# A change to a kernel

A Trainium2 kernel in Tile. Each change is traced through the code before it is run; then its result is given, and at the end why.

## The inputs

From the reference program:

~~~python
D_MODEL = 1024
BATCH = 1
SEQ = 2048
DEPTH = 1
BRANCH_WIDTH = D_MODEL // 2
N_BRANCH = 3
LN_EPS = 1e-5
RW_HEAD_DIM = 64
RW_HEADS = BRANCH_WIDTH // RW_HEAD_DIM
RW_DECAY_RANK = 64
RW_ICLR_RANK = 64
RW_GN_EPS = 64e-5
M2_HEAD_DIM = 64
M2_HEADS = BRANCH_WIDTH // M2_HEAD_DIM
M2_GROUPS = 2
M2_STATE = 128
M2_CONV = 4
M2_CHUNK = 128
M2_EPS = 1e-5
GLA_HEADS = 4
GLA_KEY_DIM = BRANCH_WIDTH // 2
GLA_VAL_DIM = BRANCH_WIDTH
GLA_GATE_RANK = 16
GLA_GATE_TAU = 16.0
GLA_CHUNK = 64
GLA_EPS = 1e-5
DEEPNORM_ALPHA = (2.0 * DEPTH) ** 0.25
DEEPNORM_BETA = (8.0 * DEPTH) ** -0.25
RW_SHIFT_WIDTH = 3 * BRANCH_WIDTH + RW_DECAY_RANK + RW_ICLR_RANK
M2_XBC_WIDTH = BRANCH_WIDTH + 2 * M2_GROUPS * M2_STATE
IN_SIZES = (RW_SHIFT_WIDTH, BRANCH_WIDTH,
            M2_XBC_WIDTH, M2_HEADS, BRANCH_WIDTH,
            GLA_KEY_DIM, GLA_KEY_DIM, GLA_VAL_DIM, GLA_GATE_RANK, BRANCH_WIDTH,
            N_BRANCH * D_MODEL)
IN_WIDTH = sum(IN_SIZES)
~~~

The reference program's inputs, by name, type and shape:

~~~text
x: float32 [1, 2048, 1024]
c: float32 [1, 1024]
ada_w: float32 [1, 1024, 3072]
ada_b: float32 [1, 3072]
w_in: float32 [1, 1024, 8344]
rw_mu: float32 [1, 1664]
rw_w0: float32 [1, 512]
rw_w_up: float32 [1, 64, 512]
rw_a0: float32 [1, 512]
rw_a_up: float32 [1, 64, 512]
rw_k_k: float32 [1, 512]
rw_k_a: float32 [1, 512]
rw_r_k: float32 [1, 8, 64]
rw_ln_g: float32 [1, 512]
rw_ln_b: float32 [1, 512]
m2_conv_w: float32 [1, 4, 1024]
m2_conv_b: float32 [1, 1024]
m2_dt_bias: float32 [1, 8]
m2_a_log: float32 [1, 8]
m2_d_skip: float32 [1, 8]
m2_norm_w: float32 [1, 512]
gla_gk_up: float32 [1, 16, 256]
gla_gk_b: float32 [1, 256]
gla_norm_w: float32 [1, 128]
w_branch: float32 [1, 3, 512, 1024]
w_out: float32 [1, 1024, 1024]
post_g: float32 [1, 1024]
post_b: float32 [1, 1024]
~~~

## The kernel

This version passes the check below. Parts that the changes do not touch are left out, as marked.

~~~python
from contextlib import contextmanager
import numpy as np
import concourse.bass as bass
from concourse import mybir
F32 = mybir.dt.float32
F32R = mybir.dt.float32r
U32 = mybir.dt.uint32
AF = mybir.ActivationFunctionType
ALU = mybir.AluOpType
PSUM = bass.MemoryType.PSUM
P = 128
SEQ = 2048
D = 1024
T = 512
NQ = SEQ // T
KD = D // P
ALPHA = 2.0 ** 0.25
CH = 64
NCH = T // CH
NU = 2
RW_C = float(np.exp(-0.5))
_V = {}
_n = 0
for _name, _cnt in (("mu", 13), ("w0", 4), ("a0", 4), ("k_k", 4), ("k_a", 4), ("r_k", 4),
                    ("ln_g", 4), ("ln_b", 4), ("cw", 32), ("cb", 8), ("dtb", 1), ("alog", 1),
                    ("dskip", 4), ("m2nw", 4), ("gkb", 2), ("glanw", 1), ("adab", 16), ("c", 8)):
    _V[_name] = _n
    _n += _cnt
NVEC = _n
_C = {}
_n = 0
for _name, _cnt in (("ident", P), ("gmask", P), ("causal", P), ("bones", P), ("one", 1),
                    ("eps5", 1), ("epsgn", 1), ("epskk", 1), ("expkk", 1), ("m24", 1),
                    ("scan64", T), ("scan128", T), ("ones", P)):
    _C[_name] = _n
    _n += _cnt
NCON = _n
def consts():
    a = np.zeros((P, NCON), np.float32)
    def put(name, v):
        v = np.asarray(v, np.float32)
        a[:, _C[name]:_C[name] + v.shape[1]] = v
    i = np.arange(P)
    put("ident", np.eye(P))
    src, dst = i[:, None] % 64, i[None, :] % 64
    put("gmask", np.where(i[None, :] < 64, src < dst, src <= dst))
    put("causal", i[:, None] <= i[None, :])
    put("bones", i[:, None] // 64 == i[None, :] // 64)
    put("one", np.ones((P, 1)))
    put("ones", np.ones((P, P)))
    t = np.arange(T)
    put("scan64", np.broadcast_to(t % CH != 0, (P, T)))
    put("scan128", np.broadcast_to(t % P != 0, (P, T)))
    put("eps5", np.full((P, 1), 1e-5))
    put("epsgn", np.full((P, 1), 64e-5))
    put("epskk", np.full((P, 1), 1e-24 * 65536.0))
    put("expkk", np.full((P, 1), 0.5 * np.log(65536.0)))
# ... lines 58 to 62 left out
SBUF_TAGS = {
    "wr": (K2, 4), "wh": (K2, 4), "wl": (K2, 4), "hTh": (K2, KD), "hTl": (K2, KD),
    "ar": (K4, 4), "bk": (K4, 4), "A": (K4, 8), "Tt": (K4, 2), "iN": (K4, 1), "iU": (K4, 1), "ld": (K4, 1),
    "v": (K2, 4), "k": (K2, 2), "y": (K2, 2), "G": (520, 1),
    "r": (K2, 1), "d": (K2, 1), "GI": (K2, 1), "ta": (K2, 1), "sq": (K2, 1), "kn": (K2, 1), "th": (K2, 1),
    "wm": (K2, 1), "sgo": (K2, 1), "p2": (K2, 1), "iX": (256, 1), "ysq": (K2, 1),
    "cA": (K2, 1), "cB": (K2, 1), "wn": (K2, 1), "SV": (K2, 2), "bt": (256, 2), "st": (K2, 2), "hs": (128, 6),
}
PSUM_TAGS = {"mm": 2, "pA": 1, "pB": 1, "pC": 1, "pD": 2, "pE": 1}
DECAY, MIX, INV, POST, LATE, NEXT, STATS = 100, -100, 200, 200, 300, 80, 40
def sb(g, tag, shape, dt=F32):
    n, bufs = SBUF_TAGS[tag]
    size = 1
    for x in shape[1:]:
        size *= x
    assert size <= n, (tag, shape)
    t = g.sp.tile([P, n], dt, name=tag, tag=tag, bufs=bufs)[0:shape[0], 0:size]
    if len(shape) == 3:
        t = t.rearrange("p (a b) -> p a b", a=shape[1])
    elif len(shape) == 4:
        t = t.rearrange("p (a b c) -> p a b c", a=shape[1], b=shape[2])
    return t
def small(g, tag, shape, bufs=2):
    return g.sp.tile(list(shape), F32, name=tag, tag=tag, bufs=bufs)
def pt(g, tag, shape=(P, T)):
    t = g.pp.tile([P, T], F32, name=tag, tag=tag, bufs=PSUM_TAGS[tag])
    size = 1
    for x in shape[1:]:
        size *= x
    t = t[0:shape[0], 0:size]
    if len(shape) == 3:
        t = t.rearrange("p (a b) -> p a b", a=shape[1])
    elif len(shape) == 4:
        t = t.rearrange("p (a b c) -> p a b c", a=shape[1], b=shape[2])
    return t
@contextmanager
def later(g, n):
    with g.tc.high_priority(-n):
        yield
TILES = {}
_cols = []
def _tile(key, parts):
    TILES[key] = len(_cols)
    _cols.append(parts)
# ... lines 107 to 125 left out
NTILE = len(_cols)
def build(tc, A, out, dbg=None, nq=NQ, phases=("m", "r", "o")):
    nc = tc.nc
    g = Ctx()
    g.tc, g.nc, g.A, g.nq = tc, nc, A, nq
    dbg = dbg or {}
    dram = tc.dram_tile
    g.y_dram = [dbg[f"y{b}"] if f"y{b}" in dbg else dram([512, SEQ], F32, name=f"yd{b}") for b in range(3)]
    g.h_dram = dbg["h"] if "h" in dbg else dram([D, SEQ], F32, name="hd")
    g.acs_dram = dram([NQ, 8, T], F32, name="acsd")
    g.gate_dram = dram([1, D], F32, name="gated")
    g.gates_dram = dram([NQ, 24, P, T], F32, name="gatesd")
    with tc.tile_pool(name="base", bufs=1) as base, tc.tile_pool(name="sp", bufs=1) as sp, \
            tc.tile_pool(name="pp", bufs=1, space=PSUM) as pp:
        g.base, g.sp, g.pp = base, sp, pp
        vec = base.tile([P, NVEC], F32, name="vec")
        nc.sync.dma_start(vec, A["vec"])
        cs = base.tile([P, _C["scan64"]], F32, name="cs")
        nc.sync.dma_start(cs, A["con"][:, :_C["scan64"]])
        g.scan = base.tile([P, T], F32, name="scan")
        g.vec = vec
        g.v = lambda name, i=0: vec[:, _V[name] + i:_V[name] + i + 1]
        g.c = lambda name, n=1: cs[:, _C[name]:_C[name] + n]
        g.ident = g.c("ident", P)
        g.cmask = base.tile([P, P], U32, name="cmask")
        nc.vector.tensor_scalar(g.cmask, g.c("causal", P), 0.5, None, ALU.is_gt)
        g.ones = base.tile([P, P], F32R, name="onesr")
        ones = sb(g, "th", [P, P])
        nc.sync.dma_start(ones, A["con"][:, _C["ones"]:_C["ones"] + P])
        nc.scalar.copy(g.ones, ones)
        g.shift = base.tile([P, KD], F32, name="shift")
        g.scale1 = base.tile([P, KD], F32, name="scale1")
        g.csil = base.tile([P, KD], F32, name="csil")
        srcs = []
        g.planned, g.gated = [0] * NQ, [0] * NQ
        if "m" in phases:
            srcs += m_weights(g, nq)
        if "r" in phases:
            srcs += r_weights(g, nq)
        if "o" in phases:
            srcs += o_weights(g, nq)
        g.W = Weights(g, srcs, 3)
        g.early = None
        g.early_o = "o" in phases
        if "m" in phases:
            g.x0 = norm_x(g, 0)
        ada(g)
        if "m" in phases:
            phase_m(g, nq)
        if "r" in phases:
            phase_r(g, nq)
        if "o" in phases:
            phase_o(g, out, nq)
def ada_tile(g, k, n, tag):
    w = sb(g, tag, [P, D])
    g.nc.sync.dma_start(w, g.A["ada_w"].rearrange("(k p) n -> k p n", p=P)[k][:, n * D:(n + 1) * D])
    return w
def ada_sum(g, k, w, acc):
    c = g.csil[:, k:k + 1]
    if k == 0:
        g.nc.vector.tensor_scalar(acc, w, c, None, ALU.mult)
    else:
        g.nc.vector.scalar_tensor_tensor(acc, w, c, acc, ALU.mult, ALU.add)
def ada(g):
    nc = g.nc
    cv = g.vec[:, _V["c"]:_V["c"] + KD]
    th = small(g, "adath", [P, KD], 1)
    nc.scalar.activation(th, cv, AF.Tanh, scale=0.5)
    nc.vector.scalar_tensor_tensor(g.csil, th, 1.0, cv, ALU.add, ALU.mult)
    nc.vector.tensor_scalar(g.csil, g.csil, 0.5, None, ALU.mult)
    ab = g.vec[:, _V["adab"]:_V["adab"] + 16]
    acc = sb(g, "ar", [P, D])
    rows = [pt(g, tag, [1, T]) for tag in ("pB", "pC")]
    for k in range(KD):
        w = ada_tile(g, k, 0, "A")
        for i in range(2):
            nc.tensor.matmul(rows[i], g.csil[:, k:k + 1], w[:, i * T:(i + 1) * T], start=k == 0, stop=k == KD - 1)
        ada_sum(g, k, ada_tile(g, k, 1, "bk"), acc)
    row = sb(g, "ar", [1, D])
    for i in range(2):
        nc.scalar.copy(row[:, i * T:(i + 1) * T], rows[i])
    col = pt(g, "pD", [P, 2, KD])
    for i in range(KD):
        nc.tensor.matmul(col[:, 0, i:i + 1], row[:, i * P:(i + 1) * P], g.c("one")[0:1], start=True, stop=True)
    nc.vector.tensor_tensor(g.shift, col[:, 0], ab[:, 0:8], ALU.add)
    for i in range(KD):
        nc.tensor.matmul(col[:, 1, i:i + 1], acc[:, i * P:(i + 1) * P], g.c("one"), start=True, stop=True)
    nc.vector.scalar_tensor_tensor(g.scale1, col[:, 1], 1.0, ab[:, 8:16], ALU.add, ALU.add)
def ada_gate(g):
    nc = g.nc
    acc = sb(g, "iU", [P, D])
    for k in range(KD):
        ada_sum(g, k, ada_tile(g, k, 2, "A"), acc)
    gb = sb(g, "ld", [1, D])
    nc.sync.dma_start(gb, g.A["adabg"][None, :])
    for n in range(2):
        ns = slice(n * 512, (n + 1) * 512)
        ps = pt(g, "pB", [1, 512])
        nc.tensor.matmul(ps, g.c("one"), acc[:, ns], start=True, stop=True)
        nc.vector.scalar_tensor_tensor(gb[:, ns], ps, 1.0, gb[:, ns], ALU.add, ALU.add)
    nc.sync.dma_start(g.gate_dram, gb)
class Weights:
    def __init__(self, g, srcs, ahead):
        self.g, self.ahead = g, ahead
        self.srcs = [s[:, i:i + 512] for s in srcs for i in range(0, s.shape[1], 512)]
        self.i = 0
        self.ready = []
    def _fetch(self):
        g, nc = self.g, self.g.nc
        src = self.srcs[self.i]
        self.i += 1
        n = src.shape[1]
        hi, lo = sb(g, "wh", [P, n], F32R), sb(g, "wl", [P, n], F32R)
        load_split(g, src, hi, lo, "wr")
        self.ready.append((hi, lo))
    def fetch(self):
        while self.i < len(self.srcs) and len(self.ready) <= self.ahead:
            self._fetch()
    def next(self):
        self.fetch()
        return self.ready.pop(0)
def wtile(g, key):
    return g.A["w_in"][TILES[key]]
def proj(g, ps, hT):
    nc = g.nc
    hh, hl = hT
    for k in range(KD):
        if k % 4 == 0:
            wh, wl = g.W.next()
        a, b = (w[:, k % 4 * P:(k % 4 + 1) * P] for w in (wh, wl))
        nc.tensor.matmul(ps, a, hh[k], start=k == 0, stop=False)
        nc.tensor.matmul(ps, a, hl[k], start=False, stop=False)
        nc.tensor.matmul(ps, b, hh[k], start=False, stop=k == KD - 1)
def split2(g, src, hi, lo):
    g.nc.scalar.copy(hi, src)
    g.nc.vector.tensor_tensor(lo, src, hi, ALU.subtract)
def colsum(g, ps, x, tags, start, stop):
    hi, lo = (sb(g, tag, [P, T], F32R) for tag in tags)
    split2(g, x, hi, lo)
    g.nc.tensor.matmul(ps, g.ones, hi, start=start, stop=False)
    g.nc.tensor.matmul(ps, g.ones, lo, start=False, stop=stop)
def load_split(g, src, hi, lo, stage):
    raw = sb(g, stage, [P, src.shape[1]])
    g.nc.sync.dma_start(raw, src)
    split2(g, raw, hi, lo)
def load_hT(g, q, stage=("wr",)):
    hh, hl = [], []
    for k in range(KD):
        a, b = sb(g, "hTh", [P, T], F32R), sb(g, "hTl", [P, T], F32R)
        load_split(g, g.h_dram[k * P:(k + 1) * P, q * T:(q + 1) * T], a, b,
                   stage[k % len(stage)])
        hh.append(a)
        hl.append(b)
    return hh, hl
def norm_x(g, q):
    nc = g.nc
    xn = []
    for tb in range(T // P):
        x = sb(g, "A", [P, D])
        nc.sync.dma_start(x, g.A["x"][q * T + tb * P:q * T + (tb + 1) * P, :])
        st = small(g, "lnst", [P, 2, 6])
        for i in range(2):
            nc.vector.bn_stats(st[:, i], x[:, i * 512:(i + 1) * 512])
        mv = small(g, "lnmv", [P, 2])
        nc.vector.bn_aggr(mv, st)
        rs = small(g, "lnrs", [P, 2])
        nc.scalar.activation(rs[:, 0:1], mv[:, 1:2], AF.Ln, bias=g.c("eps5"))
        nc.scalar.activation(rs[:, 1:2], rs[:, 0:1], AF.Exp, scale=-0.5)
        nc.vector.tensor_scalar(x, x, mv[:, 0:1], rs[:, 1:2], ALU.subtract, ALU.mult)
        xn.append(x)
    return xn
def norm_hT(g, q, xn):
    nc = g.nc
    hh, hl = [], []
    for k in range(KD):
        p = pt(g, ("pA", "pE")[k % 2])
        for tb in range(T // P):
            nc.tensor.transpose(p[:, tb * P:(tb + 1) * P], xn[tb][:, k * P:(k + 1) * P], g.ident)
        h = sb(g, "k", [P, T])
        nc.scalar.activation(h, p, AF.Identity, scale=g.scale1[:, k:k + 1], bias=g.shift[:, k:k + 1])
        nc.sync.dma_start(g.h_dram[k * P:(k + 1) * P, q * T:(q + 1) * T], h)
        a, b = sb(g, "hTh", [P, T], F32R), sb(g, "hTl", [P, T], F32R)
# ... lines 308 to 311 left out
def mproj(g, hT):
    ps = pt(g, "mm")
    proj(g, ps, hT)
    return ps
# ... lines 316 to 324 left out
        for hp in range(2):
# ... lines 326 to 331 left out
def phase_m(g, nq):
    nc, base = g.nc, g.base
    m = Ctx()
    m.cw = base.tile([P, 40], F32, name="cwh")
    nc.vector.tensor_scalar(m.cw, g.vec[:, _V["cw"]:_V["cw"] + 40], 0.5, None, ALU.mult)
    m.nw = base.tile([P, 5], F32, name="nwh")
# ... lines 338 to 341 left out
    m.ahead = base.tile([8, 1], F32, name="ahead")
    nc.scalar.activation(m.ahead, g.v("alog")[0:8], AF.Exp)
    nc.vector.tensor_scalar(m.ahead, m.ahead, -1.0, None, ALU.mult)
    m.halo = base.tile([P, 8, 3], F32, name="halo")
    nc.vector.memset(m.halo, 0.0)
# ... lines 347 to 349 left out
        a = sb(g, "A", [P, 4, P])
        nc.gpsimd.memset(a, 0.0)
        m.att.append(a)
    m.state = [None, None]
    m.stbuf = [sb(g, "st", [P, 2, 4, 64]) for _ in range(2)]
    m.gstate = [None, None]
    for q in range(nq):
        m.hT = norm_hT(g, q, norm_x(g, q) if q else g.x0)
        ps = mproj(g, m.hT)
        m.gkd = sb(g, "wm", [48, T])
        nc.scalar.copy(m.gkd[32:48], ps[32:48])
        dt = sb(g, "d", [8, T])
        nc.scalar.activation(dt, ps[0:8], AF.Identity, bias=g.v("dtb")[0:8])
        with later(g, DECAY):
            m_decays(g, m, q, dt)
        xs0 = sb(g, "bk", [P, 2, T])
        bc0 = sb(g, "ar", [P, 2, T])
        m.vt = []
        for i, (n, o) in enumerate(((0, xs0[:, 0]), (1, xs0[:, 1]), (4, bc0[:, 0]), (6, bc0[:, 1]))):
# ... lines 369 to 373 left out
        xs1 = sb(g, "bk", [P, 2, T])
        bc1 = sb(g, "ar", [P, 2, T])
        for n, o in ((2, xs1[:, 0]), (3, xs1[:, 1]), (5, bc1[:, 0]), (7, bc1[:, 1])):
            conv(g, m, n, o)
        mamba_group(g, m, q, 1, xs1, bc1)
        gates_ahead(g, m, q, ("m", "g"))
        for hp in range(2):
            gla(g, m, q, hp)
def m_decays(g, m, q, dt):
    nc = g.nc
    e, u, ln = (sb(g, tag, [8, T]) for tag in ("GI", "ta", "kn"))
    nc.scalar.activation(e, dt, AF.Abs)
    nc.scalar.activation(e, e, AF.Exp, scale=-1.0)
    nc.vector.tensor_scalar(u, e, 1.0, None, ALU.add)
    nc.scalar.activation(ln, u, AF.Ln)
    nc.vector.scalar_tensor_tensor(u, u, -1.0, e, ALU.add, ALU.subtract)
    nc.scalar.activation(e, ln, AF.Exp, scale=-1.0)
    nc.vector.tensor_tensor(u, u, e, ALU.mult)
    nc.vector.tensor_tensor(ln, ln, u, ALU.subtract)
    nc.vector.scalar_tensor_tensor(dt, dt, 0.0, ln, ALU.max, ALU.add)
    nc.vector.tensor_scalar(u, dt, m.ahead, None, ALU.mult)
    acs = sb(g, "ysq", [8, T])
    nc.vector.tensor_tensor_scan(acs, g.scan[0:8], u, 0.0, ALU.mult, ALU.add)
    nc.sync.dma_start(g.acs_dram[q], acs)
    p = pt(g, "pD", [P, 4, 2, 8])
    for b in range(4):
        nc.tensor.transpose(p[:, b, 0], dt[:, b * P:(b + 1) * P], g.ident[0:8, 0:8])
        nc.tensor.transpose(p[:, b, 1], acs[:, b * P:(b + 1) * P], g.ident[0:8, 0:8])
    m.tok = small(g, "tok", [P, 4, 2, 8])
    nc.vector.tensor_copy(m.tok, p)
def conv(g, m, i, o):
    nc = g.nc
    ps = mproj(g, m.hT)
    R = sb(g, "G", [P, T + 3])
    nc.scalar.copy(R[:, 3:], ps)
    nc.scalar.activation(o, ps, AF.Identity, scale=m.cw[:, 24 + i:25 + i], bias=m.cw[:, 32 + i:33 + i])
    nc.vector.tensor_copy(R[:, 0:3], m.halo[:, i])
    nc.vector.tensor_copy(m.halo[:, i], R[:, T:T + 3])
    for j in range(3):
        nc.vector.scalar_tensor_tensor(o, R[:, j:j + T], m.cw[:, j * 8 + i:j * 8 + i + 1], o,
                                       ALU.mult, ALU.add)
    th = sb(g, "th", [P, T])
    nc.scalar.activation(th, o, AF.Tanh)
    nc.vector.scalar_tensor_tensor(o, th, 1.0, o, ALU.add, ALU.mult)
def silu2(g, m, o):
    ps = mproj(g, m.hT)
    th = sb(g, "th", [P, T])
    g.nc.scalar.activation(th, ps, AF.Tanh, scale=0.5)
    g.nc.vector.scalar_tensor_tensor(o, th, 1.0, ps, ALU.add, ALU.mult)
def mamba_group(g, m, q, gr, xs, bc):
    nc = g.nc
# ... lines 425 to 427 left out
    for i in range(2):
        for j in range(2):
            nc.sync.dma_start(ea[64 * j:64 * j + 64, i],
                              g.acs_dram[q, h0 + 2 * i + j].partition_broadcast(64))
    nc.scalar.activation(ea, ea, AF.Exp)
    tdt = m.tok[:, :, 0, h0:h0 + 4]
    tac = m.tok[:, :, 1, h0:h0 + 4]
    zg = sb(g, "ar", [P, 2, T])
# ... lines 436 to 453 left out
        sv = sb(g, "SV", [P, 2, 4, 64])
# ... lines 455 to 467 left out
        st = m.state[gr]
# ... lines 469 to 491 left out
    pm = pt(g, "pD")
# ... lines 493 to 496 left out
        sq = sb(g, "sq", [P, T])
# ... lines 498 to 500 left out
    nc.scalar.activation(iv, pm, AF.Ln, scale=0.25 / 256, bias=g.c("eps5"))
    nc.scalar.activation(iv, iv, AF.Exp, scale=-0.5)
# ... lines 503 to 506 left out
def gla_values(g, m):
    nc = g.nc
    pv = mproj(g, m.hT)
    vc = sb(g, "ld", [P, T])
    nc.scalar.copy(vc, pv)
    p = pt(g, "pB", [P, 4, P])
    for b in range(4):
        nc.tensor.transpose(p[:, b], vc[:, b * P:(b + 1) * P], g.ident)
    vt = sb(g, "v", [P, 4, P])
    nc.scalar.copy(vt, p)
    return vt
def gla(g, m, q, hp):
# ... lines 519 to 525 left out
    nc.scalar.activation(f(d1), pg, AF.Abs, bias=gb)
    nc.scalar.activation(d1, d1, AF.Exp, scale=-1.0)
    nc.scalar.activation(d1, d1, AF.Ln, bias=1.0)
# ... lines 529 to 533 left out
    nc.scalar.activation(E1, d1, AF.Exp, scale=tau)
    nc.scalar.activation(d1, d1, AF.Exp, scale=-tau)
    nc.scalar.activation(d2, d2, AF.Exp, scale=-tau)
    nc.scalar.activation(cs, cs, AF.Exp, scale=tau)
# ... lines 538 to 543 left out
    pq = mproj(g, m.hT)
# ... lines 545 to 560 left out
        js = slice(64 * j, 64 * j + 64)
# ... lines 562 to 565 left out
    S = []
# ... lines 567 to 580 left out
    for j in range(2):
        h = hp * 2 + j
        js = slice(64 * j, 64 * j + 64)
# ... lines 584 to 589 left out
        sq = sb(g, "sq", [P, T])
# ... lines 591 to 593 left out
        pm = pt(g, "pC")
        colsum(g, pm, sq, ("cB", "p2"), True, True)
        iv = sq
        nc.scalar.activation(iv, pm, AF.Ln, scale=1.0 / P, bias=g.c("eps5"))
        nc.scalar.activation(iv, iv, AF.Exp, scale=-0.5)
        nc.vector.tensor_tensor(o, o, iv, ALU.mult)
        nc.sync.dma_start(g.y_dram[2][h * P:(h + 1) * P, q * T:(q + 1) * T], o)
BORDER = (1, 2, 0)
HALF = 4
GATES = [(b, i) for i0 in range(0, KD, HALF) for b in BORDER for i in range(i0, i0 + HALF)]
AHEAD = {("r", "r0"): 1, ("r", "r1"): 1, ("r", "v0"): 1, ("r", "v1"): 1, ("r", "g0"): 1, ("r", "g1"): 1,
         ("r", "end"): 7, ("m", "e0"): 2}
def gate_keys(g, q, point):
    n = AHEAD.get(point, 0)
    at = g.planned[q]
    g.planned[q] += n
    return [("lg", b * 8 + i) for b, i in GATES[at:at + n]]
def gates_ahead(g, m, q, point):
    nc = g.nc
    for _ in range(AHEAD.get(point, 0)):
        ps = mproj(g, m.hT)
        t = sb(g, "th", [P, T])
        nc.scalar.activation(t, ps, AF.Tanh, scale=0.5)
        nc.sync.dma_start(g.gates_dram[q, g.gated[q]], t)
        g.gated[q] += 1
def r_weights(g, nq):
    keys = []
    for q in range(nq):
        keys.append("wdad")
        for u in range(4 // NU):
            hps = range(u * NU, (u + 1) * NU)
            last = u == 4 // NU - 1 and q == nq - 1
            for i, hp in enumerate(hps):
                for point, key in (("k", ("k", hp)), ("r", ("r", hp))):
                    keys += gate_keys(g, q, ("r", point + str(i))) + [key]
            for i, hp in enumerate(hps):
                for point, key in (("v", ("v", hp)), ("g", ("rg", hp))):
                    keys += gate_keys(g, q, ("r", point + str(i))) + [key]
# ... lines 632 to 634 left out
def phase_r(g, nq):
# ... lines 636 to 639 left out
    m.up = sb(g, "cA", [P, 512], F32R), sb(g, "cB", [P, 512], F32R)
    load_split(g, g.A["rw_up"], *m.up, "sq")
    def vop(name, n, out, mul, add):
        t = base.tile([P, n], F32, name=out)
        nc.vector.tensor_scalar(t, v[:, _V[name]:_V[name] + n], mul, add, ALU.mult, ALU.add)
        return t
# ... lines 646 to 649 left out
    m.kab = vop("k_a", 4, "kab", -0.5, 1.0)
    m.lng = vop("ln_g", 4, "lngh", 0.5, 0.0)
    m.lnb = vop("ln_b", 4, "lnbh", 0.5, 0.0)
    m.rkh = vop("r_k", 4, "rkh", 0.5, 0.0)
    m.prev = base.tile([P, 13], F32, name="prev")
    nc.vector.memset(m.prev, 0.0)
    nu = 4 // NU
    m.state = [None] * nu
    m.stbuf = [sb(g, "st", [P, 2, NU, CH]) for _ in range(nu)]
    nlane = NU * 2 * NCH * 2
    m.nd = g.tc.dram_tile([nq * nu, 2 * NU, 64, NCH, P], F32, name="nd")
    m.ud, m.td = (g.tc.dram_tile([nq * nu, nlane, 1024], F32, name=n) for n in ("ud", "td"))
    m.sd = g.tc.dram_tile([nq * 4, 2, P, T], F32, name="sd")
    for q in range(nq):
        m.hT = load_hT(g, q, KEYS if q else ("wr",))
        wm = rw_mix(g, m, 12, "sq")
        nc.scalar.activation(wm[0:64], wm[0:64], AF.Tanh)
        m.wm = sb(g, "wm", [P, T], F32R), sb(g, "wn", [P, T], F32R)
        split2(g, wm, *m.wm)
        for u in range(nu):
            hps = [rw_keys(g, m, q, u * NU + i, str(i)) for i in range(NU)]
            with later(g, INV):
                rw_inverse(g, m, q * nu + u, hps)
            for i, h in enumerate(hps):
                rw_values(g, m, q, u * NU + i, h, str(i))
            if q == nq - 1 and u == nu - 1:
                gates_ahead(g, m, q, ("r", "end"))
            if g.early_o and q == nq - 1 and u == nu - 1:
                ys = o_load(g, 0, BORDER[:2], EARLY)
                g.early = load_hT(g, 0, KEYS[4:]), ys
            rw_merge(g, m, hps)
            rw_chain(g, m, q, u, hps)
def rw_mix(g, m, i, tag):
    nc = g.nc
    ps = mproj(g, m.hT)
    o = sb(g, tag, [P, T])
    mu = g.v("mu", i)
    with later(g, MIX):
        nc.scalar.activation(o, ps, AF.Copy, scale=m.mu1[:, i:i + 1])
        nc.vector.scalar_tensor_tensor(o[:, 1:T], ps[:, 0:T - 1], mu, o[:, 1:T], ALU.mult, ALU.add)
        nc.vector.scalar_tensor_tensor(o[:, 0:1], m.prev[:, i:i + 1], mu, o[:, 0:1], ALU.mult, ALU.add)
        nc.vector.tensor_copy(m.prev[:, i:i + 1], ps[:, T - 1:T])
    return o
def rw_keys(g, m, q, hp, at):
    nc = g.nc
    h = Ctx()
    cb = lambda t: t.rearrange("p (c t) -> p c t", c=NCH)
    col = lambda t: t[:, hp:hp + 1]
    pw, pa = pt(g, "pA"), pt(g, "pB")
    for n, (a, b) in enumerate(((0, 0), (0, 1), (1, 0))):
        for o, js in ((pw, slice(0, 64)), (pa, slice(64, 128))):
            nc.tensor.matmul(o, m.up[a][js, hp * P:(hp + 1) * P], m.wm[b][js], start=n == 0, stop=n == 2)
    cs = sb(g, "d", [P, T])
    nc.scalar.activation(cs, pw, AF.Tanh, scale=0.5, bias=col(m.w0h))
    nc.vector.tensor_scalar(cs, cs, 1.0, None, ALU.add)
    nc.vector.tensor_tensor_scan(cs, g.scan, cs, 0.0, ALU.mult, ALU.add)
    G = sb(g, "G", [P, NCH, CH + 1])
    nc.gpsimd.memset(G[:, :, 0:1], 1.0)
    nc.scalar.activation(G[:, :, 1:], cb(cs), AF.Exp, scale=-0.5 * RW_C)
    GI = sb(g, "GI", [P, T])
    nc.scalar.activation(GI, cs, AF.Exp, scale=0.5 * RW_C)
    h.gc = small(g, "gc", [P, NCH], 4)
    nc.vector.tensor_copy(h.gc, G[:, :, CH])
    ta = sb(g, "ta", [P, T])
    nc.scalar.activation(ta, pa, AF.Tanh, scale=0.5, bias=col(m.a0h))
    gates_ahead(g, m, q, ("r", "k" + at))
    k = rw_mix(g, m, 4 + hp, "k")
    sq = sb(g, "sq", [P, T])
    nc.scalar.activation(sq, k, AF.Square, scale=g.v("k_k", hp))
    pn = pt(g, "pA")
    nc.tensor.matmul(pn, g.c("bones", P), sq, start=True, stop=True)
    nc.scalar.activation(sq, pn, AF.Relu, bias=g.c("m24"))
    nc.scalar.activation(sq, sq, AF.Ln, scale=65536.0, bias=g.c("epskk"))
    nc.scalar.activation(sq, sq, AF.Exp, scale=-0.5, bias=g.c("expkk"))
    kn = sb(g, "kn", [P, T])
    nc.vector.scalar_tensor_tensor(kn, k, g.v("k_k", hp), sq, ALU.mult, ALU.mult)
    gates_ahead(g, m, q, ("r", "r" + at))
    r = rw_mix(g, m, hp, "r")
    h.ar = sb(g, "ar", [P, NCH, 2, CH])
    h.bk = sb(g, "bk", [P, NCH, 2, CH])
    nc.vector.tensor_tensor(h.ar[:, :, 1], cb(r), G[:, :, 1:], ALU.mult)
    nc.vector.tensor_tensor(h.ar[:, :, 0], cb(kn), G[:, :, 0:CH], ALU.mult)
    nc.vector.scalar_tensor_tensor(kn, ta, 1.0, kn, ALU.add, ALU.mult)
    nc.vector.scalar_tensor_tensor(h.bk[:, :, 0], cb(kn), -0.5, cb(GI), ALU.mult, ALU.mult)
    nc.vector.tensor_scalar(ta, ta, col(m.kah), col(m.kab), ALU.mult, ALU.add)
    nc.vector.tensor_tensor(k, k, ta, ALU.mult)
    nc.vector.tensor_tensor(h.bk[:, :, 1], cb(k), cb(GI), ALU.mult)
    nc.vector.scalar_tensor_tensor(k, r, col(m.rkh), k, ALU.mult, ALU.mult)
    h.rk = k
    h.A = []
    for j in range(2):
        js = slice(64 * j, 64 * j + 64)
        A = sb(g, "A", [P, NCH, P])
        for c4 in range(0, NCH, 4):
            p = pt(g, "pB", [P, 4, P])
            for i in range(4):
                c = c4 + i
                nc.tensor.matmul(p[:, i], h.bk[js, c].rearrange("p x t -> p (x t)"),
                                 h.ar[js, c].rearrange("p x t -> p (x t)"), start=True, stop=True)
            nc.vector.tensor_tensor(A[:, c4:c4 + 4], p, g.c("gmask", P)[:, None, :].to_broadcast([P, 4, P]),
                                    ALU.mult)
        h.A.append(A)
    return h
def rw_values(g, m, q, hp, h, at):
# ... lines 754 to 756 left out
    pb = pt(g, "pA")
    nc.tensor.matmul(pb, g.c("bones", P), h.rk, start=True, stop=True)
    p2 = sb(g, "p2", [P, T])
    nc.vector.tensor_tensor(p2, pb, h.v, ALU.mult)
    gates_ahead(g, m, q, ("r", "g" + at))
    pg = mproj(g, m.hT)
    th = sb(g, "th", [P, T])
    nc.scalar.activation(th, pg, AF.Tanh, scale=0.5)
    sg = sb(g, "sgo", [P, T])
    nc.vector.scalar_tensor_tensor(sg, th, 1.0, pg, ALU.add, ALU.mult)
    nc.vector.scalar_tensor_tensor(p2, p2, m.lnb[:, hp:hp + 1], sg, ALU.add, ALU.mult)
    nc.sync.dma_start(m.sd[q * 4 + hp, 0], sg)
    nc.sync.dma_start(m.sd[q * 4 + hp, 1], p2)
def rw_inverse(g, m, ui, hps):
    nc = g.nc
    NH = 2 * NU
    nl = NH * NCH * 2
    view = lambda d: d[ui].rearrange("(b h c) (r t) -> r h c b t", h=NH, c=NCH, b=2, r=32)
    ud, td = view(m.ud), view(m.td)
    N = sb(g, "iN", [nl, 32, 32])
    for i, h in enumerate(hps):
        for j in range(2):
            hd = 2 * i + j
            nc.sync.dma_start(m.nd[ui, hd], h.A[j][0:64])
            for b in range(2):
                ln = (b * NH + hd) * NCH
                rows = slice(32 * b, 32 * b + 32)
                nc.sync.dma_start(N[ln:ln + NCH], m.nd[ui, hd, rows, :, rows].rearrange("r c t -> c r t"))
    U = sb(g, "iU", [nl, 32, 32])
    nc.gpsimd.memset(U, 0.0)
    nc.gpsimd.memset(U.rearrange("l r t -> l (r t)")[:, 0:1024:33], 1.0)
    for t in range(31):
        a, b = t + 1, 31 - t
        x = sb(g, "iX", [nl, a, b])
        nc.vector.tensor_tensor(x, U[:, 0:a, t:t + 1].to_broadcast([nl, a, b]),
                                N[:, t:t + 1, t + 1:].to_broadcast([nl, a, b]), ALU.mult)
        nc.vector.tensor_tensor(U[:, 0:a, t + 1:], U[:, 0:a, t + 1:], x, ALU.add)
    nc.sync.dma_start(m.ud[ui].rearrange("l (r t) -> l r t", r=32), U)
    V = sb(g, "iN", [nl, 32, 32])
    nc.vector.tensor_copy(V, U.rearrange("l r t -> l t r"))
    nc.sync.dma_start(m.td[ui].rearrange("l (r t) -> l r t", r=32), V)
    m.td11 = td[:, :, :, 0]
    m.Tt = sb(g, "Tt", [P, NU, NCH, CH])
    for j in range(2):
        nc.gpsimd.memset(m.Tt[64 * j + 32:64 * j + 64, :, :, 0:32], 0.0)
        for b in range(2):
            for i in range(NU):
                nc.sync.dma_start(m.Tt[64 * j + 32 * b:64 * j + 32 * b + 32, i, :, 32 * b:32 * b + 32],
                                  ud[:, 2 * i + j, :, b])
def rw_merge(g, m, hps):
    nc = g.nc
    Tt = m.Tt
    for i, h in enumerate(hps):
        T11 = sb(g, "ysq", [32, 2 * NCH, 32])
        nc.sync.dma_start(T11.rearrange("p (h c) t -> p h c t", h=2), m.td11[:, 2 * i:2 * i + 2])
        px = pt(g, "pE", [P, NCH, 32])
        for j in range(2):
            for c in range(NCH):
                nc.tensor.matmul(px[64 * j + 32:64 * j + 64, c], h.A[j][0:32, c, 32:64],
                                 T11[:, j * NCH + c], start=True, stop=True)
        X = sb(g, "iX", [P, NCH, 32])
        for j in range(2):
            rs = slice(64 * j + 32, 64 * j + 64)
            nc.scalar.copy(X[rs], px[rs])
        p = pt(g, "pE", [P, NCH, 32])
        for j in range(2):
            rs = slice(64 * j + 32, 64 * j + 64)
            for c in range(NCH):
                nc.tensor.matmul(p[64 * j:64 * j + 32, c], X[rs, c], Tt[rs, i, c, 32:64],
                                 start=True, stop=True)
        for j in range(2):
            rs = slice(64 * j, 64 * j + 32)
            nc.scalar.copy(Tt[rs, i, :, 32:64], p[rs])
def rw_chain(g, m, q, u, hps):
    nc = g.nc
    Tt = m.Tt
    S = m.state[u]
    gc = small(g, "gcu", [P, NU, NCH])
    for i, h in enumerate(hps):
        nc.gpsimd.tensor_copy(gc[:, i], h.gc)
    y = [sb(g, "y", [P, T]) for _ in hps]
    SV = None
    for c in range(NCH):
        if c % 2 == 0:
            pv = pt(g, "pD", [P, NU, P])
            for i, h in enumerate(hps):
                nc.tensor.transpose(pv[:, i], h.v[:, c * CH:(c + 2) * CH], g.ident)
            SV = sb(g, "SV", [P, 2, NU, P])
            nc.scalar.copy(SV[64:128, 0], pv[0:64])
            nc.scalar.copy(SV[64:128, 1], pv[64:128])
        sv = SV[:, c % 2]
        ahead = pt(g, "pD", [P, 4, P])
        pb = ahead[:, 0:2]
        for i, h in enumerate(hps):
            nc.tensor.transpose(pb[:, i], h.bk[:, c].rearrange("p x t -> p (x t)"), g.ident)
        bt = sb(g, "bt", [P, NU, P])
        nc.scalar.copy(bt, pb)
        pv = ahead[:, 2].rearrange("p (i t) -> p i t", i=NU)
        for i, h in enumerate(hps):
            for j in range(2):
                nc.tensor.matmul(pv[64 * j:64 * j + 64, i], h.A[j][64:128, c, 0:64],
                                 sv[64:128, i, 64 * j:64 * j + 64], start=True, stop=True)
        P1 = sb(g, "hs", [P, NU, CH])
        nc.scalar.copy(P1, pv)
        now = pt(g, "pC", [P, 4, P])
        if S is not None:
            pc = now[:, 0].rearrange("p (i t) -> p i t", i=NU)
            for i, h in enumerate(hps):
                for j in range(2):
                    js = slice(64 * j, 64 * j + 64)
                    nc.tensor.matmul(pc[js, i], h.ar[js, c, 0], S[js, i], start=True, stop=True)
            nc.vector.tensor_tensor(P1, pc, P1, ALU.add)
        for j in range(2):
            js = slice(64 * j, 64 * j + 64)
            pc = (now[0:64, 1], ahead[0:64, 3])[j].rearrange("p (i t) -> p i t", i=NU)
            for i in range(NU):
                nc.tensor.matmul(pc[:, i], Tt[js, i, c], P1[js, i], start=True, stop=True)
            (nc.vector.tensor_copy if j else nc.scalar.copy)(sv[0:64, :, js], pc)
        ps = now[:, 2].rearrange("p (i t) -> p i t", i=NU)
        for i, h in enumerate(hps):
            for j in range(2):
                js = slice(64 * j, 64 * j + 64)
                nc.tensor.matmul(ps[js, i], bt[:, i, js], sv[:, i, js], start=True, stop=True)
        if c % 4 == 0:
            py = pt(g, "pE", [P, NU, 4, CH])
        for i, h in enumerate(hps):
            for j in range(2):
                js = slice(64 * j, 64 * j + 64)
                o = py[js, i, c % 4]
                nc.tensor.matmul(o, sv[:, i, js], h.A[j][:, c, 64:128], start=True, stop=S is None)
                if S is not None:
                    nc.tensor.matmul(o, S[js, i], h.ar[js, c, 1], start=False, stop=True)
        if c % 4 == 3:
            for i in range(NU):
                nc.scalar.copy(y[i][:, (c - 3) * CH:(c + 1) * CH],
                               py[:, i].rearrange("p c t -> p (c t)"))
        Sn = m.stbuf[u][:, c % 2]
        gb = gc[:, :, c:c + 1].to_broadcast([P, NU, CH])
        if S is None:
            nc.vector.tensor_tensor(Sn, ps, gb, ALU.mult)
        else:
            nc.vector.tensor_tensor(Sn, ps, S, ALU.add)
            nc.vector.tensor_tensor(Sn, Sn, gb, ALU.mult)
        S = Sn
    m.state[u] = S
    with later(g, POST):
        for i in range(NU):
            rw_norm(g, m, q, u * NU + i, y[i])
def rw_norm(g, m, q, hp, y):
    nc = g.nc
    ld = sb(g, "ld", [P, 2, T])
    nc.sync.dma_start(ld, m.sd[q * 4 + hp].rearrange("x p t -> p x t"))
    pm = pt(g, "pE")
    nc.tensor.matmul(pm, g.c("bones", P), y, start=True, stop=True)
    nc.vector.scalar_tensor_tensor(y, pm, -1.0 / 64, y, ALU.mult, ALU.add)
    sq = sb(g, "ysq", [P, T])
    nc.scalar.activation(sq, y, AF.Square)
    pq = pt(g, "pE")
    nc.tensor.matmul(pq, g.c("bones", P), sq, start=True, stop=True)
    nc.scalar.activation(sq, pq, AF.Ln, scale=1.0 / 64, bias=g.c("epsgn"))
    nc.scalar.activation(sq, sq, AF.Exp, scale=-0.5)
    nc.vector.tensor_tensor(y, y, sq, ALU.mult)
    nc.vector.scalar_tensor_tensor(y, y, m.lng[:, hp:hp + 1], ld[:, 0], ALU.mult, ALU.mult)
    nc.vector.tensor_tensor(y, y, ld[:, 1], ALU.add)
    nc.sync.dma_start(g.y_dram[0][hp * P:(hp + 1) * P, q * T:(q + 1) * T], y)
KEYS = ("d", "GI", "ta", "kn", "r", "sq", "G", "th")
EARLY, STAGE = KEYS[:4], ("SV", "st")
def o_weights(g, nq):
    srcs = []
    for q in range(nq):
        for n, (b, i) in enumerate(GATES):
            if n >= g.planned[q]:
                srcs.append(wtile(g, ("lg", b * 8 + i)))
            srcs.append(g.A["w_branch"][b * 8 + i])
        for n in range(2):
            if n == 0 or q < nq - 1:
                srcs += [g.A["w_out"][n, k] for k in range(KD // 2)]
    return srcs
def o_load(g, q, branches, stage):
    tags = {1: ("A",) * 4, 2: ("bk", "bk", "ar", "ar"), 0: ("A",) * 4}
    ys = {}
    for b in branches:
        ys[b] = []
        for k in range(4):
            t = sb(g, tags[b][k], [P, 2, T], F32R)
            load_split(g, g.y_dram[b][k * P:(k + 1) * P, q * T:(q + 1) * T], t[:, 0], t[:, 1],
                       stage[k % len(stage)])
            ys[b].append(t)
    return ys
def phase_o(g, out, nq):
    nc = g.nc
    gate1 = sb(g, "ld", [P, D])
    nc.sync.dma_start(gate1, g.gate_dram[0].partition_broadcast(P))
    post = []
    for n in range(2):
        row = []
        for name, tag in (("post_g", ("sgo", "p2")[n]), ("post_b", ("cB", "G")[n])):
            t = sb(g, tag, [P, 512])
            nc.sync.dma_start(t, g.A[name][n * 512:(n + 1) * 512].partition_broadcast(P))
            row.append(t)
        post.append(row)
    mtags = ("iN", "iU", "ar", "ar", "Tt", "Tt", "bk", "bk")
    xtags = ("y", "y", "d", "GI", "ta", "kn", "r", "wm")
    branch = 0
    for q in range(nq):
        if q == 0:
            hT, ys = g.early or (load_hT(g, 0), o_load(g, 0, BORDER[:2], EARLY))
            ys.update(o_load(g, 0, BORDER[2:], STAGE))
        else:
            ys, hT = nxt
        mg = []
        acc = {}
        for n, (b, i) in enumerate(GATES):
# ... lines 970 to 978 left out
            for k in range(4):
                a, l = wh[:, k * P:(k + 1) * P], wl[:, k * P:(k + 1) * P]
                yh, yl = ys[b][k][:, 0], ys[b][k][:, 1]
                nc.tensor.matmul(pb, a, yh, start=k == 0, stop=False)
                nc.tensor.matmul(pb, a, yl, start=False, stop=False)
                nc.tensor.matmul(pb, l, yh, start=False, stop=k == 3)
            if i not in acc:
                acc[i] = sb(g, ("v", "v", "sq", "cA")[i % HALF], [P, T])
                nc.vector.scalar_tensor_tensor(acc[i], sg, 1.0, pb, ALU.add, ALU.mult)
            else:
# ... lines 989 to 995 left out
        if q + 1 < nq:
            with later(g, NEXT):
                nxt = o_load(g, q + 1, BORDER[:2], STAGE)
                nxt = nxt, load_hT(g, q + 1, STAGE)
# ... lines 1000 to 1008 left out
        if q == nq - 1:
            hh, hl = [], []
            for k in range(KD):
                a, b = sb(g, "hTh", [P, T], F32R), sb(g, "hTl", [P, T], F32R)
                load_split(g, g.A["w_out"][1, k // 2][:, (k % 2) * 512:(k % 2 + 1) * 512], a, b,
                           STAGE[k % 2])
                hh.append(a)
                hl.append(b)
        st = small(g, "ost", [P, 4, 2, 6], 1)
        for n in range(2):
            po = [pt(g, tag) for tag in (("mm", "mm", "pA", "pB"), ("pE", "pC", "pD", "pD"))[n]]
            last = n == 1 and q == nq - 1
            def column(tb, k, w1, w2):
                mh, ml = (mg[k][:, i, tb * P:(tb + 1) * P] for i in range(2))
                nc.tensor.matmul(po[tb], mh, w1, start=k == 0, stop=False)
                nc.tensor.matmul(po[tb], mh, w2, start=False, stop=False)
                nc.tensor.matmul(po[tb], ml, w1, start=False, stop=k == KD - 1)
            if not last:
                for k in range(KD):
                    w = g.W.next()
                    for tb in range(4):
                        column(tb, k, *w)
            for tb in range(4):
                if last:
                    for k in range(KD):
                        column(tb, k, hh[k], hl[k])
                t = sb(g, ("th", "ysq")[tb % 2], [P, T])
                nc.vector.tensor_tensor(t, po[tb], gate1[:, n * 512:(n + 1) * 512], ALU.mult)
                nc.vector.scalar_tensor_tensor(xr[tb][n], xr[tb][n], ALPHA, t, ALU.mult, ALU.add)
                with later(g, STATS if n == 0 or not last else 0):
                    nc.vector.bn_stats(st[:, tb, n], xr[tb][n])
                if last:
                    last_norm(g, q, (tb,), xr, st, post, out)
        if q < nq - 1:
            with later(g, LATE):
                last_norm(g, q, range(4), xr, st, post, out)
def last_norm(g, q, tbs, xr, st, post, out):
    nc = g.nc
    n = len(tbs)
    mv, rs = small(g, "omv", [P, 4, 2])[:, 0:n], small(g, "ors", [P, 4])[:, 0:n]
    for i, tb in enumerate(tbs):
        nc.vector.bn_aggr(mv[:, i], st[:, tb])
    nc.scalar.activation(rs, mv[:, :, 1], AF.Ln, bias=g.c("eps5"))
    nc.scalar.activation(rs, rs, AF.Exp, scale=-0.5)
    for i, tb in enumerate(tbs):
        for j in range(2):
# ... lines 1055 to 1058 left out
def layout(**i):
    f = np.float32
    ch = lambda a: np.ascontiguousarray(np.asarray(a).reshape(-1, P).T)
    vec = np.zeros((P, NVEC), f)
    def put(name, v):
        vec[:v.shape[0], _V[name]:_V[name] + v.shape[1]] = v
# ... lines 1065 to 1075 left out
    w = np.asarray(i["w_in"])[0]
    kt = lambda a: a.reshape(-1, P, a.shape[1]).transpose(1, 0, 2)
    wt = np.zeros((NTILE, P, KD, P), f)
    for t, parts in enumerate(_cols):
        for c0, n, at in parts:
# ... lines 1081 to 1083 left out
    wo = np.asarray(i["w_out"])[0]
    wot = np.ascontiguousarray(wo.reshape(KD // 2, 2, P, 2, 512).transpose(3, 0, 2, 1, 4))
    return {
        "x": np.ascontiguousarray(i["x"][0]),
        "vec": vec, "con": consts(),
        "w_in": wt.reshape(NTILE, P, KD * P),
        "w_branch": wbt.reshape(24, P, 512),
        "w_out": wot.reshape(2, KD // 2, P, 1024),
        "ada_w": np.ascontiguousarray(i["ada_w"][0]),
        "adabg": np.ascontiguousarray(i["ada_b"][0][2048:]),
# ... lines 1094 to 1098 left out
def kernel(**inputs):
    import concourse.bacc as bacc
    import concourse.tile as tile
    from concourse.bass_utils import run_bass_kernel_spmd
    nc = bacc.Bacc("TRN2", target_bir_lowering=False, num_devices=1)
    arrays = layout(**{k: np.asarray(v) for k, v in inputs.items()})
    A = {k: nc.dram_tensor("in_" + k, v.shape, mybir.dt.from_np(v.dtype), kind="ExternalInput").ap()
         for k, v in arrays.items()}
    out = nc.dram_tensor("out_0_dram", (SEQ, D), F32, kind="ExternalOutput").ap()
    with tile.TileContext(nc) as tc:
        build(tc, A, out)
    r = run_bass_kernel_spmd(nc, [{"in_" + k: v for k, v in arrays.items()}], core_ids=[0])
    return r.results[0]["out_0_dram"].reshape(1, SEQ, D)
~~~

## The check

Each version is built for the chip and then run in the instruction-level simulator with its race detector on. The run must end, and the outputs must be finite and agree with the reference within bounds. A version can fail by a data race, a semaphore race, a deadlock, NaN or inf, wrong values, a read of memory that it has not written, or a refusal by the build. The simulator fills memory that was never written with NaN and refuses most reads of bytes that still belong to an earlier tile. Tile gives a tile its slot at its first write; tiles of one tag take their slots in the order in which the code first writes them, while other ready work may be reordered; a deadlock over slots is found when the kernel is built.

## Change 1, to the kernel above

~~~diff
--- before.py
+++ after.py
@@ -7,6 +7,7 @@
 U32 = mybir.dt.uint32
 AF = mybir.ActivationFunctionType
 ALU = mybir.AluOpType
+AX = mybir.AxisListType
 PSUM = bass.MemoryType.PSUM
 P = 128
 SEQ = 2048
@@ -189,7 +190,7 @@
 def ada(g):
     nc = g.nc
     cv = g.vec[:, _V["c"]:_V["c"] + KD]
-    th = small(g, "adath", [P, KD], 1)
+    th = sb(g, "GI", [P, KD])
     nc.scalar.activation(th, cv, AF.Tanh, scale=0.5)
     nc.vector.scalar_tensor_tensor(g.csil, th, 1.0, cv, ALU.add, ALU.mult)
     nc.vector.tensor_scalar(g.csil, g.csil, 0.5, None, ALU.mult)
@@ -834,7 +835,6 @@
     gc = small(g, "gcu", [P, NU, NCH])
     for i, h in enumerate(hps):
         nc.gpsimd.tensor_copy(gc[:, i], h.gc)
-    y = [sb(g, "y", [P, T]) for _ in hps]
     SV = None
     for c in range(NCH):
         if c % 2 == 0:
@@ -878,18 +878,20 @@
                 js = slice(64 * j, 64 * j + 64)
                 nc.tensor.matmul(ps[js, i], bt[:, i, js], sv[:, i, js], start=True, stop=True)
         if c % 4 == 0:
-            py = pt(g, "pE", [P, NU, 4, CH])
+            py = pt(g, "pE", [P, 2, NU, P])
+        rows = slice(64 * (c % 2), 64 * (c % 2) + 64)
         for i, h in enumerate(hps):
             for j in range(2):
                 js = slice(64 * j, 64 * j + 64)
-                o = py[js, i, c % 4]
-                nc.tensor.matmul(o, sv[:, i, js], h.A[j][:, c, 64:128], start=True, stop=S is None)
+                o = py[rows, c % 4 // 2, i, js]
+                nc.tensor.matmul(o, h.A[j][:, c, 64:128], sv[:, i, js], start=True, stop=S is None)
                 if S is not None:
-                    nc.tensor.matmul(o, S[js, i], h.ar[js, c, 1], start=False, stop=True)
+                    nc.tensor.matmul(o, h.ar[js, c, 1], S[js, i], start=False, stop=True)
         if c % 4 == 3:
-            for i in range(NU):
-                nc.scalar.copy(y[i][:, (c - 3) * CH:(c + 1) * CH],
-                               py[:, i].rearrange("p c t -> p (c t)"))
+            y = sb(g, "y", [P, 2, NU, P])
+            nc.scalar.copy(y, py)
+            with later(g, POST):
+                rw_norm(g, m, q, u, c // 4, y)
         Sn = m.stbuf[u][:, c % 2]
         gb = gc[:, :, c:c + 1].to_broadcast([P, NU, CH])
         if S is None:
@@ -899,26 +901,36 @@
             nc.vector.tensor_tensor(Sn, Sn, gb, ALU.mult)
         S = Sn
     m.state[u] = S
-    with later(g, POST):
-        for i in range(NU):
-            rw_norm(g, m, q, u * NU + i, y[i])
-def rw_norm(g, m, q, hp, y):
-    nc = g.nc
-    ld = sb(g, "ld", [P, 2, T])
-    nc.sync.dma_start(ld, m.sd[q * 4 + hp].rearrange("x p t -> p x t"))
-    pm = pt(g, "pE")
-    nc.tensor.matmul(pm, g.c("bones", P), y, start=True, stop=True)
-    nc.vector.scalar_tensor_tensor(y, pm, -1.0 / 64, y, ALU.mult, ALU.add)
-    sq = sb(g, "ysq", [P, T])
-    nc.scalar.activation(sq, y, AF.Square)
-    pq = pt(g, "pE")
-    nc.tensor.matmul(pq, g.c("bones", P), sq, start=True, stop=True)
-    nc.scalar.activation(sq, pq, AF.Ln, scale=1.0 / 64, bias=g.c("epsgn"))
-    nc.scalar.activation(sq, sq, AF.Exp, scale=-0.5)
-    nc.vector.tensor_tensor(y, y, sq, ALU.mult)
-    nc.vector.scalar_tensor_tensor(y, y, m.lng[:, hp:hp + 1], ld[:, 0], ALU.mult, ALU.mult)
-    nc.vector.tensor_tensor(y, y, ld[:, 1], ALU.add)
-    nc.sync.dma_start(g.y_dram[0][hp * P:(hp + 1) * P, q * T:(q + 1) * T], y)
+def rw_norm(g, m, q, u, half, y):
+    nc = g.nc
+    t = slice(half * 4 * CH, (half + 1) * 4 * CH)
+    ld = sb(g, "ld", [P, 2, NU, 4 * CH])
+    for i in range(NU):
+        nc.sync.dma_start(ld[:, :, i], m.sd[q * 4 + u * NU + i, :, :, t].rearrange("x p t -> p x t"))
+    ng = 4 * NU
+    y8 = y.rearrange("p c i (j x) -> p (c i j) x", j=2)
+    st = small(g, "gst", [P, 2, ng], 1)
+    wide = lambda a: a[:, :, None].to_broadcast([P, ng, CH])
+    nc.vector.reduce_sum(st[:, 0], y8, axis=AX.X)
+    nc.vector.scalar_tensor_tensor(y8, wide(st[:, 0]), -1.0 / 64, y8, ALU.mult, ALU.add)
+    sq = sb(g, "ysq", [P, ng, CH])
+    nc.scalar.activation(sq, y8, AF.Square)
+    nc.vector.reduce_sum(st[:, 1], sq, axis=AX.X)
+    nc.scalar.activation(st[:, 1], st[:, 1], AF.Ln, scale=1.0 / 64, bias=g.c("epsgn"))
+    nc.scalar.activation(st[:, 1], st[:, 1], AF.Exp, scale=-0.5)
+    nc.vector.tensor_tensor(y8, y8, wide(st[:, 1]), ALU.mult)
+    p = pt(g, "pE", [P, NU, 2, P])
+    for i in range(NU):
+        for c in range(2):
+            nc.tensor.transpose(p[:, i, c], y[:, c, i], g.ident)
+    p = p.rearrange("p i c t -> p i (c t)")
+    o = sb(g, "ysq", [P, NU, 4 * CH])
+    for i in range(NU):
+        hp = u * NU + i
+        nc.vector.scalar_tensor_tensor(o[:, i], p[:, i], m.lng[:, hp:hp + 1], ld[:, 0, i], ALU.mult, ALU.mult)
+    nc.vector.tensor_tensor(o, o, ld[:, 1], ALU.add)
+    nc.sync.dma_start(g.y_dram[0][u * NU * P:(u + 1) * NU * P, q * T + t.start:q * T + t.stop]
+                      .rearrange("(i p) t -> p i t", p=P), o)
 KEYS = ("d", "GI", "ta", "kn", "r", "sq", "G", "th")
 EARLY, STAGE = KEYS[:4], ("SV", "st")
 def o_weights(g, nq):
~~~

### Trace

1. Hunks in order.
- `AX` alias, used by two new `reduce_sum` calls.
- `ada`: `th` moves from its own tag `adath` to tag `GI` (1 slot).
- `rw_chain`: the two `y` tiles of [P, T] per unit are removed.
- `rw_chain`: `py` (tag `pE`, 1 bank) becomes [P, 2, NU, P]; matmul operands are swapped; the output is `py[rows, c % 4 // 2, i, js]`; one `y` tile and one `rw_norm` call per four chunks.
- `rw_norm`: half loads of `m.sd` into `ld`, new tag `gst`, free-axis statistics, four transposes into `pE`, `o` on tag `ysq`, one DMA to `y_dram[0]`.

2. `th` on `GI`: is the slot free? [P, 8] fits. `activation(th, cv, AF.Tanh...)` writes all 8 columns before `scalar_tensor_tensor(g.csil, th, ...)` reads them. `norm_x(g, 0)`, traced earlier, uses `A` and small tags only. The next printed `GI` tile is `e` in `m_decays`, downstream of `csil`, so no cycle forms.

3. Shapes of the swapped matmuls. Before: lhsT `sv[:, i, js]` [128, 64 values], rhs `h.A[j][:, c, 64:128]` [128, 64 times], out [value, time]. Now lhsT is A and rhs is sv, so out is [time, value], the transpose. Second matmul: lhsT `h.ar[js, c, 1]` [64 keys, 64 times], rhs `S[js, i]` [64 keys, 64 values], both starting at partition 64j; out [time, value]. The sum is the transpose of the old sum. `py` has 2·2·128 = 512 fp32 columns, one bank.

4. Coverage of `py`. c=0: partitions 0-63, columns 0-255. c=1: partitions 64-127, columns 0-255. c=2: partitions 0-63, columns 256-511. c=3: partitions 64-127, columns 256-511. c=4 takes a new tile and c=7 completes it likewise. Within a chunk (i, j) gives column i·128 + j·64. Every element is written before `nc.scalar.copy(y, py)`.

5. Written-bits. The Trainium skill's page "PSUM — Partial Sum Buffer" states that a start matmul clears the bits of the bank on the quadrants it writes, and leaves data alone. Each `start=True` matmul is followed directly by its `start=False` partner on the same region, and that page states matmuls start and complete in program order. Could the scheduler slip another start matmul of the same bank and quadrant between the pair? The four pairs of a chunk now share quadrants, where before two did (i = 0, 1 for one j). Same-bank TensorE instructions of one tile keep queue order under Tile, so the pairs stay intact. With S None (q=0, c=0) the single matmul has `stop=True`.

6. Row tiles in bank `pE`. The same page warns that two TensorE writes from different row tiles of one tiling mode into one bank and quadrant collide, and Tile does not guard that case. Sequence for c=1, i=0: M1 K=128 (rows 0-127) to partitions 64-127; M2 K=64, rows 0-63, same partitions; M3 K=128; M4 K=64, rows 64-127, the same partitions 64-127, columns 64-127. Then i=1 repeats: rows 0-63, then rows 64-127. In the old code `py[js, ...]` tied row tile j to partitions 64j, so the two row tiles never met in a quadrant. Now `rows` depends on c, and both row tiles write the same bank and quadrants.

7. Is that pair ordered? M2 and M4 are separated by M3, a full-height matmul that occupies all row groups, including those M2 uses and those M4 needs. The Trainium skill's page "TensorE: Matmul & The Clock Gate" describes concurrency for matmuls in distinct row groups; M3 overlaps both neighbours in rows, so M2 with M3 and M3 with M4 are not distinct row tiles, and matmuls start and end in order. The passing code shows where the author separated banks: `(now[0:64, 1], ahead[0:64, 3])[j]`, where row tiles follow one another directly. Whether a full-height matmul between two row tiles counts as a separation for the race detector, the Trainium skill does not say. No semaphore lies between M2 and M4. In `rw_keys`, `A` matmuls of j=0 and j=1 use separate `pB` tiles with a vector read between them. So this is a new pattern; physically M3 holds M4 back from overlapping M2's streaming. The suspicion remains possible, not certain.

8. Slots of `pE` (1). Order written: py(0-3), p(half 0), py(4-7), p(half 1). py(0-3) is released after the copy to `y`. p needs `y` normalised; py(4-7) needs p released, i.e. the two `scalar_tensor_tensor` reads, which need `o`, `ld`. `ld` (1 slot): its loads read `m.sd`, stored in `rw_values` before the chain. `ysq` (1 slot): T11 twice in `rw_merge`, then sq, o, sq, o. `sq` is last read by `reduce_sum(st[:, 1], sq)`, before `o` is written. `o` is freed by its DMA. `gst` (1 slot) is freed after the multiply. `y` has 2 slots, one tile per half. Every wait points to earlier code. In the last unit, `o_load`/`load_hT` stage on `KEYS` tags, none of these four. The `SV` tile of c=4,5 waits on readers from c=0,1 only. No cycle.

9. Statistics. `y` is [time 128, c 2, i 2, 128]; `y8` merges (c i j) into 8 contiguous groups of 64, each one head at one time step. `ng` = 8. Sum over X gives `st[:, 0]` [128, 8]; subtracting sum/64 centres; `sq` is 8·64 = 512 elements; Ln with scale 1/64 and `epsgn`, then Exp(-0.5), equals the old formula. All operands are SBUF fp32 starting at partition 0. Both halves of `st` are written before reading.

10. Transposes. `y[:, c, i]` is [128 times, 128 channels]; partition r is time (2c)·64 + r within the half, since rows 64-127 hold the odd chunk. `p[:, i, c]` is [channel, time]; "(c t)" gives 256 consecutive times. Channel j·64 + x matches the old partition order, so `m.lng[:, hp]` applies. One PSUM input per vector instruction.

11. DMAs. `ld` is 2·2·256 = 1024 elements, the size the old [P, 2, T] took. `m.sd[idx, :, :, t]` as "p x t" is [128, 2, 256], matching `ld[:, :, i]`. `ld[:, 1]` is [128, 2, 256] like `o`. Store: u=0 rows 0-255, u=1 rows 256-511; q=3, half 1 covers columns 1792-2047. All of `y_dram[0]` is covered once.

12. Space: `adath` leaves and `gst` enters, each a small padded tile, which explains the first swap; the net change is small.

13. Weighing. Values, coverage, slots and shapes close. The riskiest new access is the pair of K=64 matmuls from row tiles 0 and 64 into one `pE` quadrant set. The line between them, `matmul(o, h.A[j][:, c, 64:128], sv[:, i, js], start=True, ...)`, uses all 128 rows and separates them. A bank-conflict report is the leading alternative, but the forecast is a pass.

Verdict before the run: it passes the check (chance of passing: 66 in 100).

### Result

The version failed with a data race.

~~~text
PsumBankConflict: PSUM bank conflict (core 0): PE WRITE(pE_9080) and the earlier PE WRITE(pE_9080) both use PSUM bank 5, partitions 64-95, and nothing orders them: the earlier instruction is PE instruction #4256 and engine PE is only synchronized with PE instructions through #4251. PSUM collision: two Tensor Engine matmuls from different row tiles (stationary operands at SBUF partitions 0 and 64, tiling mode 64x64) write the same PSUM bank quadrant (partitions 64-127 and 64-127) without ordering. The PE array runs different row tiles of one tiling mode concurrently; on trn2 this is NRT error 1004 (PSUM_COLLISION) at 4 or more fp32 columns per matmul and silently wrong sums at 1-2 columns.
Prior Instruction I-9114 :  PE Matmult out=[dt.float32@pE_9080_set+32768:[[512, 64], [1, 64]]] in=[dt.float32@st_8022_set:[[512, 64], [1, 64]], dt.float32@ar_8277_set+192:[[1024, 64], [1, 64]]] start_tensor_calc=False stop_tensor_calc=True tile_size=(64, 64) tile_position=(0, 64) 
Current Instruction I-9116 :  PE Matmult out=[dt.float32@pE_9080_set+32832:[[512, 64], [1, 64]]] in=[dt.float32@st_8022_set+32768:[[512, 64], [1, 64]], dt.float32@ar_8277_set+65728:[[1024, 64], [1, 64]]] start_tensor_calc=False stop_tensor_calc=True tile_size=(64, 64) tile_position=(64, 64) 
~~~

## Trying a fix

Step 6 found it; step 7 trusted M3 wrongly. I-9114 (stationary partition 0) and I-9116 (64) are its M2 and M4, tile 64x64, both on `pE_9080` partitions 64-127, set off by `py[rows, ...]`. Head j must again own partitions 64j; that needs no ninth bank.

~~~diff
--- before.py
+++ after.py
@@ -879,15 +879,14 @@
                 nc.tensor.matmul(ps[js, i], bt[:, i, js], sv[:, i, js], start=True, stop=True)
         if c % 4 == 0:
-            py = pt(g, "pE", [P, 2, NU, P])
-        rows = slice(64 * (c % 2), 64 * (c % 2) + 64)
+            py = pt(g, "pE", [P, 4, NU, CH])
         for i, h in enumerate(hps):
             for j in range(2):
                 js = slice(64 * j, 64 * j + 64)
-                o = py[rows, c % 4 // 2, i, js]
+                o = py[js, c % 4, i]
                 nc.tensor.matmul(o, h.A[j][:, c, 64:128], sv[:, i, js], start=True, stop=S is None)
                 if S is not None:
                     nc.tensor.matmul(o, h.ar[js, c, 1], S[js, i], start=False, stop=True)
         if c % 4 == 3:
-            y = sb(g, "y", [P, 2, NU, P])
+            y = sb(g, "y", [P, 4, NU, CH])
             nc.scalar.copy(y, py)
             with later(g, POST):
@@ -909,5 +908,5 @@
         nc.sync.dma_start(ld[:, :, i], m.sd[q * 4 + u * NU + i, :, :, t].rearrange("x p t -> p x t"))
     ng = 4 * NU
-    y8 = y.rearrange("p c i (j x) -> p (c i j) x", j=2)
+    y8 = y.rearrange("p c i x -> p (c i) x")
     st = small(g, "gst", [P, 2, ng], 1)
     wide = lambda a: a[:, :, None].to_broadcast([P, ng, CH])
@@ -920,8 +919,10 @@
     nc.scalar.activation(st[:, 1], st[:, 1], AF.Exp, scale=-0.5)
     nc.vector.tensor_tensor(y8, y8, wide(st[:, 1]), ALU.mult)
-    p = pt(g, "pE", [P, NU, 2, P])
+    p = pt(g, "pE", [P, NU, 4, CH])
     for i in range(NU):
-        for c in range(2):
-            nc.tensor.transpose(p[:, i, c], y[:, c, i], g.ident)
+        for c in range(4):
+            for j in range(2):
+                js = slice(64 * j, 64 * j + 64)
+                nc.tensor.matmul(p[js, i, c], y[js, c, i], g.ident[js, js], start=True, stop=True)
     p = p.rearrange("p i c t -> p i (c t)")
     o = sb(g, "ysq", [P, NU, 4 * CH])
~~~

Row tile j now writes only partitions 64j to 64j+63, in the chain and in the 16 identity matmuls that turn 64x64 blocks. `py`, `y` and `p` still hold 512 columns, and `y8` still has 8 groups of 64, so the final layout and slot order stay. A wrong block order or a later fault that this race hid remains possible, but the index arithmetic closes, so a pass is likely. Chance of passing: 87 in 100.

The patched version passed the check.

The run confirms that the pair in `pE` is gone and that values agree; it was not run on a chip. The patch cures the fault. It gives up stacking two chunks on the partitions: 16 64x64 matmuls replace four transposes. "Head j must again own partitions 64j" is too strong, since separate banks also serve. "Row tile j now writes only partitions 64j to 64j+63, in the chain" holds for `py`, not for `ahead[0:64, 3]`.

## Why change 1 failed

The PSUM page of step 5 and the message agree on the rule: software must synchronise two row tiles of one tiling mode that write one bank and quadrant. Before the change, `py[js, i, c % 4]` kept each head's K=64 matmul on its own quadrants. Overlapping writes of this kind raise error 1004 on a chip at 4 or more fp32 columns per matmul, and these write 64; no run here shows whether this pair overlaps there.

The trace in hindsight. Step 6 found the exact pair. Step 7 discounted it: "physically M3 holds M4 back from overlapping M2's streaming". On order, the TensorE page gives that matmuls start in order and end in order, and it describes one matmul's drain overlapping the next one's fill. Neither amounts to M4 starting after M2 ends. Step 7 itself recorded "No semaphore lies between M2 and M4". Step 13 nevertheless stated that the middle line "uses all 128 rows and separates them".

The printed code pointed the other way: `(now[0:64, 1], ahead[0:64, 3])[j]` already splits two row tiles with common partitions over two banks. A stated rule was broken with no wait to close it, so the race should have ranked first. The patched version passed with its slots, statistics and final layout as steps 8, 9 and 10 had them, apart from the smaller blocks and from the layout of `y`, whose partitions now hold head j and the time within one chunk.

To carry over. When a change swaps matmul operands or re-indexes a PSUM output so that its partitions no longer follow the operands' start partition, list row tile, bank and quadrant for each matmul that uses only part of the 128 rows. Two row tiles of one tiling mode on one bank and quadrant need separate quadrants, separate banks, or a wait or an explicit drain between them; a full-height matmul issued between them did not count as ordering in this check.
